# A change to a kernel

A Trainium2 kernel in raw Bass. Each change is traced through the code before it is run; then its result is given, and at the end why.

## The inputs

From the reference program:

~~~python
D_MODEL = 1024
BATCH = 1
SEQ = 256
DEPTH = 2
CHUNK = 64
N_MIXERS = 2
HEAD_SIZE = 64
N_HEADS = D_MODEL // HEAD_SIZE
D_FF = 4 * D_MODEL
CONV_WIDTH = 3
D_DECAY_LORA = 64
D_AAA_LORA = 64
D_MV_LORA = 32
D_GATE_LORA = 160
N_CONV_LAYERS = (DEPTH + 1) // 2
N_RWKV_LAYERS = DEPTH // 2
N_VRES = max(N_RWKV_LAYERS - 1, 0)
N_MOD = 6
NORM_EPS = 1e-6
GN_EPS = 64e-5
Q_BLOCK = 128
HEAD_DIM = 64
A_HEADS = D_MODEL // HEAD_DIM
A_KV_HEADS = 4
IDX_HEADS = 8
IDX_DIM = 64
TOPK_MAX = 256
B_HEADS = D_MODEL // HEAD_DIM
D_FF_2 = 4 * D_MODEL
ROPE_THETA = 10000.0
EPS = 1e-6
N_A = DEPTH // 2
N_B = DEPTH - N_A
A_Q = A_HEADS * HEAD_DIM
A_KV = A_KV_HEADS * HEAD_DIM
A_QI = IDX_HEADS * IDX_DIM
A_IN = A_Q + 2 * A_KV + A_QI + IDX_DIM + IDX_HEADS
A_SPLITS = [A_Q, A_Q + A_KV, A_Q + 2 * A_KV, A_Q + 2 * A_KV + A_QI, A_Q + 2 * A_KV + A_QI + IDX_DIM]
B_QK = B_HEADS * HEAD_DIM
B_KV_IN = 2 * B_QK + B_HEADS
_drawn_inputs = setup_inputs
def setup_inputs(seed=0):
    out = dict(first_inputs(seed))
    for name, value in second_inputs(seed + 1).items():
        if name != "x":
            out[name + "_2"] = value
    return out
def setup_inputs(seed=0):
    import zlib
    import numpy as np
    out = dict(_drawn_inputs(seed))
    spreads = {}
    factors = {'rw_w1': 6.603,
     'rw_w2': 5.769,
     'rw_a0': 2.797,
     'rw_a1': 3.127,
     'rw_a2': 2.884,
     'rw_ln_w': 2.964,
     'rw_ln_b': 4.306,
     'g_kv_2': 29.45,
     'g_attn_b_2': 28.976,
     'g_mlp_2': 4.816,
     'g_final_2': 30.468}
    for name, (base, spread) in spreads.items():
        noise = np.random.default_rng([zlib.crc32(name.encode()), seed]).standard_normal(out[name].shape)
        drawn = base * np.exp(spread * noise) if base else spread * noise
        out[name] = __import__('jax').numpy.asarray(drawn.astype(out[name].dtype))
    for name, factor in factors.items():
        out[name] = (out[name] * factor).astype(out[name].dtype)
    return out
~~~

## The kernel

This version passes the check below. Parts that the changes do not touch are left out, as marked.

~~~python
from contextlib import ExitStack
import concourse.bass as bass
import numpy as np
from concourse import mybir
ALU = mybir.AluOpType
ACT = mybir.ActivationFunctionType
F32 = mybir.dt.float32
F32R = mybir.dt.float32r
AX_X = mybir.AxisListType.X
P = 128
SEQ = 256
D = 1024
KT = D // P
QT = SEQ // P
FF = 4 * D
GROUPS = FF // D
HD = 64
HEADS = D // HD
# ... lines 19 to 27 left out
RD, RA, RG = 64, 64, 160
# ... lines 29 to 42 left out
CONST_COLS, CONST_AT = {}, [0]
# ... lines 44 to 50 left out
def constant_table():
    t = np.zeros((P, N_CONST), np.float32)
    def put(name, a):
        lo, hi = CONST_COLS[name]
# ... lines 55 to 84 left out
def build(nc, A, out):
    with ExitStack() as ctx:
        sems = {}
        def sem(name):
            if name not in sems:
                sems[name] = ctx.enter_context(nc.semaphore(name))
            return sems[name]
# ... lines 92 to 97 left out
        def at(name, shape, off, dt=F32):
            return nc.alloc_sbuf_tensor_at(name, shape, dt, offset=off)
        def new(name, shape, dt=F32):
            return at(name, shape, here(4 * int(np.prod(shape[1:]))), dt)
        FM = [P, KT, SEQ]
# ... lines 103 to 109 left out
        x = new("x", [P, QT, D])
# ... lines 111 to 115 left out
        tmp = new("tmp", FM)
        sq_off = top[0]
        sq = new("sq", FM)
        r_off = [here(FMB) for _ in range(6)]
        scr_off = here(26 * 1024)
# ... lines 121 to 123 left out
        const = [at(f"const{i}", [P, n], o) for i, (n, o) in enumerate(zip(part_cols, const_off))]
# ... lines 125 to 134 left out
        def c_(name):
            lo, hi = CONST_COLS[name]
            i = max(i for i in range(3) if CONST_AT[i] <= lo)
            return const[i][:, lo - CONST_AT[i]:hi - CONST_AT[i]]
        ident, mean_w, ones_w, head_ones, head_mean, rot_w = (c_(n) for n in ("ident", "mean", "ones", "head_ones", "head_mean", "rot"))
# ... lines 140 to 144 left out
        QUERY = (slice(0, P), slice(P, PACK))
        HALF = D // 2
        xs_sq, xs_rw = at("xs_sq", [P, QT, D], sq_off), at("xs_rw", [P, QT, D], r_off[2])
        junk_start, junk_later = at("junk_start", [P, 2, HALF], scr_off), at("junk_later", [P, 2, HALF], act_off[1])
# ... lines 149 to 151 left out
        gate_rows = [at(f"gate_row{i}", [P, D], o) for i, o in enumerate((sq_off + 4096, scr_off + 20 * 1024, sq_off + 4096, r_off[0]))]
        final_row, out_row = at("final_row", [P, D], r_off[0] + 4096), at("out_row", [P, D], r_off[0])
        vec_in = at("vec_in", [P, 3, P], scr_off + 8192)
        ada_off = act_off + [tmp_off] + r_off[0:5]
        ada_buf = [at(f"ada_buf{i}", [P, 2, D], o) for i, o in enumerate(ada_off)]
# ... lines 157 to 159 left out
        b_gate = at("b_gate", FM, scr_off + 16 * 1024)
        PADT = SEQ + 2
        u_pad = at("u_pad", [P, KT, PADT], scr_off)
        conv_y = at("conv_y", [P, 2, SEQ], scr_off + 8320)
        zf = [at(f"zf{i}", [P, 2, SEQ], scr_off + 12 * 1024 + 2048 * i) for i in range(2)]
        relu_b = [at(f"relu{i}", [P, 2, SEQ], scr_off + 16 * 1024 + 2048 * i) for i in range(2)]
        up_sum = [at(f"up_sum{i}", [P, 2, SEQ], scr_off + 16 * 1024 + 2048 * i) for i in range(2)]
        RW = [at(f"rw{i}", FM, r_off[i]) for i in range(6)]
        rw_r, rw_k, rw_v, rw_c, rw_a, rw_kk = RW
        lora1 = at("lora1", [P, KT, RD + RA + RG], scr_off)
# ... lines 170 to 177 stand in the diff
        ka_mix, ss_inv = at("ka_mix", FM, act_off[2]), at("ss_inv", FM, act_off[3])
        neg_ka = small[:, 40:48]
        rms_fin, rms_both, rms_square = (small[:, 48 + 2 * i:50 + 2 * i] for i in range(3))
        ss_f = small[:, 54:58].rearrange("p (a n) -> p a n", a=QT)
        root_row, sin_root, cos_root = (rstd[:, i, :] for i in range(3))
# ... lines 183 to 190 left out
        def scratch_new(name, shape):
            off = scr_off + next_at[1]
# ... lines 193 to 206 left out
        y_wkv, g_wkv = tmp, sq
# ... lines 208 to 214 left out
        vB_tok = at("vB_tok", [P, QT, D], r_off[2])
# ... lines 216 to 223 left out
        f_z = at("f_z", [P, SEQ], scr_off + 10 * 1024)
        f_e = at("f_e", [P, SEQ], scr_off + 11 * 1024)
        f_l = at("f_l", [P, SEQ], scr_off + 16 * 1024)
        f_cum = at("f_cum", [P, SEQ], scr_off + 17 * 1024)
        f_neg = at("f_neg", [P, SEQ], scr_off + 18 * 1024)
        b_f = at("b_f", [P, 1], scr_off + 24 * 1024)
        cum_q = at("cum_q", [P, QT, HEADS], scr_off + 24 * 1024 + 64)
        pair_bias = [at(f"pair_bias{i}", [P, 2, PACK], scr_off + 18 * 1024 + 3072 * i) for i in range(2)]
        pair_logit = [at(f"pair_logit{i}", [P, 2, PACK], r_off[5] + 3072 * i) for i in range(2)]
        pair_probs = [at(f"pair_probs{i}", [P, 2, PACK], scr_off + 3072 * i) for i in range(2)]
        pair_turned = at("pair_turned", [P, 2, 3, P], scr_off + 8192)
        pair_stat = [at(f"pair_stat{i}", [P, 3, QT, 2], scr_off + 11264 + 64 * i) for i in range(2)]
        out_tok = at("out_tok", [P, QT, D], scr_off)
        assert top[0] <= nc.sbuf_usable_end, (top[0], nc.sbuf_usable_end)
        acc = [ctx.enter_context(nc.psum_tensor(f"acc{i}", [P, 2, SEQ], F32)) for i in range(4)]
        un_pair = ctx.enter_context(nc.psum_tensor("un", [P, 2, 2, SEQ], F32))
        side_pair = ctx.enter_context(nc.psum_tensor("side", [P, 2, 2, SEQ], F32))
# ... lines 241 to 246 stand in the diff
                    3: (('bonus', 1),), 4: (('var', 2),), 6: (('bonus', 2),), 7: (('bonus', 3),)}
        GROUP_ACT = {0: (('square', 0),), 1: (('square', 1), ('root', 0)), 3: (('root', 1), ('square', 2)),
                     4: (('shift', 0),), 5: (('shift', 1), ('root', 2)), 7: (('shift', 2),), 9: (('shift', 3),)}
        GROUP_DVE = {0: (('center', 0), ('center', 1)), 1: (('bonus', 0),), 2: (('center', 2),), 3: (('bonus', 1),),
# ... lines 251 to 258 left out
        def cols(w, c0, n=UC, r0=0):
            return [(0, n, w[r0:r0 + D, c0:c0 + n].rearrange("(t p) n -> p t n", p=P))]
# ... lines 261 to 276 left out
        def add_mlp(w1, w2):
            first = len(units)
            for g in range(GROUPS):
                for j in range(UPD):
                    add(cols(w1, g * D + j * UC))
                add_wide(w2, g * D)
            return first
        w_in_a, w_kv = A["w_in_a_2"][0], A["w_kv_b_2"]
        U_CONV_IN = add_dense(A["conv_w_in"][0], 3 * D)
        U_CONV_OUT = add_wide(A["conv_w_out"][0])
        U_MLP = [add_mlp(A["mlp_w1"][0], A["mlp_w2"][0])]
        U_RWK = add_dense(A["rw_w_rkv"][0, 1], D)
        U_RWR = add_dense(A["rw_w_rkv"][0, 0], D)
        U_RWV = add_dense(A["rw_w_rkv"][0, 2], D)
        U_RWO = add_wide(A["rw_w_o"][0])
        U_MLP.append(add_mlp(A["mlp_w1"][1], A["mlp_w2"][1]))
        A_K, A_V, A_QI, A_KI = D, D + 256, D + 512, D + 1024
# ... lines 294 to 302 left out
        U_OA = add_wide(A["w_o_a_2"][0], 0, BY_ROWS)
        U_MLP.append(add_mlp(A["w_up_2"][0], A["w_down_2"][0]))
        U_F = add([(0, HEADS, cols(w_kv, 2 * D, HEADS)[0][2]), (HEADS, 32, cols(w_kv, 0, 32 - HEADS)[0][2])])
# ... lines 306 to 316 left out
        W_HALF = (slice(0, KT // 2), slice(KT // 2, KT))
# ... lines 318 to 342 left out
        const_in, const_b_in, x_loaded, vec_loaded, lora_loaded, bf_loaded = (sem(n) for n in ("const_in", "const_b_in", "x_loaded", "vec_loaded", "lora_loaded", "bf_loaded"))
# ... lines 344 to 399 left out
        for n, step in enumerate(wkv_prepare):
# ... lines 401 to 413 left out
        HEAD = (slice(0, HD), slice(HD, P))
        def pair_banks(p):
            return (acc[0], acc[1]) if p < PAIRS_BESIDE else (un[0], un[1])
        four_banks = (acc[3], acc[2], acc[3], un[0])
# ... lines 418 to 427 left out
        def _(sp):
            sp.dma_start(vec_in[:, 0:2, :], A["vec_table"][0:2 * P].rearrange("(t r) q -> r t q", r=P)).then_inc(vec_loaded, 16)
            sp.dma_start(vec_in[0:N_VEC - 2 * P, 2, :], A["vec_table"][2 * P:]).then_inc(vec_loaded, 16)
            sp.dma_start(const[0][:], A["const_table"][:, CONST_AT[0]:CONST_AT[1]]).then_inc(const_in, 16)
            sp.dma_start(x[:], A["x"][0].rearrange("(a p) d -> p a d", p=P)).then_inc(x_loaded, 16)
            def load_unit(u):
                if u >= NSTAGE:
                    sp.wait_ge(lo_made, 2 * (u - NSTAGE + 1))
                for lo, hi, src in units[u]:
                    sp.dma_start(stage_wide[u % NSTAGE] if u in wide else stage[u % NSTAGE][:, :, lo:hi], src).then_inc(landed[u % NSTAGE], 32 // len(units[u]))
            def load_piece(k):
                if k >= ADA_ONCE + ADA_RING:
                    sp.wait_ge(ada_used, k - ADA_RING + 1)
                sp.dma_start(ada_buf[ada_slot(k)][:], ada_src(k)).then_inc(ada_landed[ada_slot(k) - ADA_ONCE], 16)
            def row_of(vec):
                return A["vec_table"][vec:vec + KT].rearrange("t q -> (t q)").unsqueeze(0).to_broadcast([P, D])
            for k in range(ADA_FIRST):
                if k == ADA_FIRST - 1:
                    load_unit(0)
                sp.dma_start(ada_buf[ada_slot(k)][:], ada_src(k)).then_inc(ada_first_landed[k], 16)
            for u in range(1, NU):
                if u == U_MLP[0] + 8:
                    sp.dma_start(const[1][:], A["const_table"][:, CONST_AT[1]:CONST_AT[2]]).then_inc(sem("const_mid_in"), 16)
                    sp.wait_ge(sem("x_ready"), x_done(N_MLP0))
                    for (lo, hi, _), name in zip(LORA_COLS, ("rw_w1", "rw_a1", "rw_g1")):
                        sp.dma_start(lora1[:, :, lo:hi], A[name][0].rearrange("(t p) n -> p t n", p=P)).then_inc(sem("lora1_loaded"), 16)
                if u == U_RWK + NSTAGE:
                    sp.wait_ge(sem("x_ready"), x_done(N_RW))
# ... lines 456 to 462 stand in the diff
                    sp.dma_start(final_row[:], row_of(VEC_FINAL)).then_inc(sem("final_row_in"), 16)
                if u == U_MLP[3] + UPD:
                    sp.wait_ge(sem("x_ready"), x_done(N_MLP3))
                    sp.dma_start(out_row[:], row_of(VEC_GFIN)).then_inc(sem("out_row_in"), 16)
                if u == U_F:
                    sp.wait_ge(sem("x_ready"), x_done(N_MLP2))
                    sp.dma_start(b_f[:], A["b_f_2"].unsqueeze(0).to_broadcast([P // HEADS, HEADS])).then_inc(bf_loaded, 16)
# ... lines 470 to 473 left out
                elif u > NSTAGE and u + 8 < N_ADA:
                    load_piece(u + 8)
            out_v = out[0].rearrange("(a p) d -> p a d", p=P)
            for k, (a, n) in enumerate(pieces(N_CONV)):
                sp.wait_ge(sem("out_made"), k + 1)
                sp.dma_start(x_piece(out_v, a, n), x_piece(out_tok, a, n)).then_inc(sem("stored"), 16)
            sp.wait_ge(sem("stored"), 16 * 4)
        tp_done, x_ready = sem("tp_done"), sem("x_ready")
        sq_ready, ss_summed, log_done, root_ready, rms_ready = (sem(n) for n in ("sq_ready", "ss_summed", "log_done", "root_ready", "rms_ready"))
        xs_low_made, xs_high_made, turned, first_done = (sem(n) for n in ("xs_low_made", "xs_high_made", "turned", "first_done"))
        row_done, row_out, out_made, final_made = (sem(n) for n in ("row_done", "row_out", "out_made", "final_made"))
        scaled_made, sq_f_ready, both_ready, square_ready, root_row_done, root_row_out, tables_made = (
# ... lines 486 to 492 stand in the diff
        g_done, gk_done, tok_done, tok_out, inv_ready, lak_ready, end_ready = (
            sem(n) for n in ("g_done", "gk_done", "tok_done", "tok_out", "inv_ready", "lak_ready", "end_ready"))
        xn_read, nm_ready, t1_done, t1_out, dx_done = (sem(n) for n in ("xn_read", "nm_ready", "t1_done", "t1_out", "dx_done"))
        rhs_done, rhs_out, u_done, u_out, y_done, y_out, s_done, state_ready = (
# ... lines 497 to 509 left out
        def _(pool):
# ... lines 511 to 519 left out
            for lo, hi, which in LORA_COLS:
                mu = vecT[:, VEC_MU + 8 * which:VEC_MU + 8 * which + 8].unsqueeze(2).to_broadcast([P, KT, hi - lo])
                G.tensor_tensor(lora1_mu[:, :, lo:hi], lora1[:, :, lo:hi], mu, ALU.mult).then_inc(lora1_scaled, 1)
# ... lines 523 to 529 left out
            def build_bk(s):
                pool.wait_ge(sem("exp_ready"), 2 * s + 2)
                pool.wait_ge(tok_done, 2 * s)
                t = slice(2 * s, 2 * s + 2)
# ... lines 534 to 537 left out
            def build_ar(s):
                if s >= 2:
                    pool.wait_ge(y_done, CHUNKS * (s - 1))
                t = slice(2 * s, 2 * s + 2)
# ... lines 542 to 546 left out
            def gate_products(s):
                t = slice(2 * s, 2 * s + 2)
                spread = lambda vec: vecT[:, vec + 2 * s:vec + 2 * s + 2].unsqueeze(2).to_broadcast([P, 2, SEQ])
                link(G.tensor_tensor(rw_c[:, t, :], rw_r[:, t, :], rw_k[:, t, :], ALU.mult))
                G.tensor_tensor(rw_c[:, t, :], rw_c[:, t, :], spread(VEC_RK), ALU.mult).then_inc(rk_ready, 1)
                if s == 0:
                    pool.wait_ge(lora2_out, 20)
# ... lines 554 to 557 left out
            for s in range(SLOTS):
                for j in WKV_LEVELS[1:]:
                    for q in range(2):
# ... lines 561 to 564 left out
                        G.tensor_tensor(n_m[(j - 1) % 2][:, q, :, :], nb_t[s % 2][:, q, :, 0:CHUNK],
                                        level_t[:, j, :].unsqueeze(1).to_broadcast([P, CHUNKS, CHUNK]), ALU.mult).then_inc(nm_ready, 1)
# ... lines 567 to 607 left out
        def _(act):
            A_ = nc.scalar.activation
            def split_half(u, s):
# ... lines 611 to 617 left out
                half = W_HALF[s]
                if u == U_F:
                    A_(four_of(w_hi[u % 2], half), four_times(stage[u % NSTAGE], half), ACT.Copy).then_inc(hi_made, 1)
                    return
                A_(w_hi[u % 2][:, half, 0:n], stage[u % NSTAGE][:, half, 0:n], ACT.Copy).then_inc(hi_made, 1)
# ... lines 623 to 645 left out
            def norm_root(n, a):
                act.wait_ge(ss_summed, QT * n + a + 1)
                A_(ss_log[:, a:a + 1], ss_all[:, a:a + 1], ACT.Ln, bias=eps_norm, scale=1.0 / D).then_inc(log_done, 1)
                act.wait_ge(log_done, QT * n + a + 1)
                A_(root[:, a:a + 1], ss_log[:, a:a + 1], ACT.Exp, scale=-0.5).then_inc(root_ready, 1)
            def scale_high(n, a):
                if n in TURNED:
                    act.wait_ge(rms_ready, QT * n + a + 1)
                    A_(x_piece(xs_of(n), a, 1), x_piece(x, a, 1), ACT.Copy, scale=rms[:, a:a + 1]).then_inc(xs_high_made, 1)
# ... lines 655 to 679 left out
            def both_roots(n):
                act.wait_ge(ss_summed, QT * n + QT)
                A_(ss_log, ss_all, ACT.Ln, bias=eps_norm, scale=1.0 / D).then_inc(log_done, QT)
                act.wait_ge(log_done, QT * n + QT)
                A_(root, ss_log, ACT.Exp, scale=-0.5).then_inc(root_ready, QT)
            def tiles_high(n, tiles, dst, gain_):
                for t in tiles:
# ... lines 687 to 691 left out
                    A_(dst[:, t, :], raw_tile(t), ACT.Copy, scale=gain_[:, t:t + 1]).then_inc(h_hi_made, 1)
# ... lines 693 to 717 left out
            def norm_split(n, gain_, shift, later=None):
                base = H_BASE[n]
                for t in range(KT):
# ... lines 721 to 726 left out
                    A_(h_hi[:, t, :], tmp[:, t, :], ACT.Copy).then_inc(h_hi_made, 1)
                if later is not None:
                    split(later)
            def row_copy(r, low, high):
                act.wait_ge(row_done, r + 1)
                A_(gate_rows[r][:, 0:HALF], flat(low), ACT.Copy)
                A_(gate_rows[r][:, HALF:D], flat(high), ACT.Copy).then_inc(row_out, 1)
            def z_split(zc, j):
                act.wait_ge(zf_ready, zf_count(zc))
                A_(z_hi[:, 2 * j:2 * j + 2, :], zf[zc % 2][:], ACT.Copy).then_inc(z_hi_made, 1)
            def evac(u, v, dst, scale=1.0):
                act.wait_ge(unit_done, u + 1)
                A_(dst, un[v % 2][:], ACT.Copy, scale=scale).then_inc(un_free, 1)
            def mlp(m, n_next, gain_next=None):
                u, v, zc = U_MLP[m], V_MLP[m], Z_MLP[m]
                for g in range(GROUPS):
                    for j in range(UPD):
# ... lines 744 to 747 left out
                        else:
                            act.wait_ge(unit_done, uu + 1)
                            A_(up_sum[j % 2][:], up_pair[j % 2][:, :, 1, :], ACT.Copy).then_inc(low_copied, 1)
# ... lines 751 to 753 left out
                        else:
# ... lines 755 to 757 left out
                            if m == 0:
                                copy_set(ada_set_copied_at(S_MLP + 2 * UPD * g + j))
                                if g == GROUPS - 1:
                                    row_copy(1, stat_ps, misc)
                        if g == 0 and m >= 2:
# ... lines 763 to 766 left out
                            elif j == 2:
# ... lines 768 to 773 left out
                    elif n_next in DEFERRED:
# ... lines 775 to 777 left out
            def copy_set(s):
# ... lines 779 to 783 left out
                A_(ada_row[s % 2][:], ada_sums(s)[:, s % 2, :], ACT.Copy).then_inc(ada_copied, 1)
# ... lines 785 to 793 left out
            for j in range(12):
                if j < 8:
                    dst = (b_gate if j < 4 else tmp)[:, 2 * (j % 4):2 * (j % 4) + 2, :]
# ... lines 797 to 801 left out
                if j == 8:
                    row_copy(0, acc[0], acc[1])
# ... lines 804 to 808 left out
            def mix_split(m):
                act.wait_ge(mix_ready, m + 1)
                A_(mix_dst[m // KT][:, m % KT, :], mixf[:, m % 4, :], ACT.Copy).then_inc(mix_hi, 1)
# ... lines 812 to 814 left out
            for m in range(KT, 2 * KT):
                mix_split(m)
            def wkv_build(s):
                if s:
                    act.wait_ge(built, s)
# ... lines 820 to 834 stand in the diff
                    if n % 2 == 0:
                        act.wait_ge(lora2_done, 2 * half + n // 2 + 1)
                    A_(rw_a[:, t, :], acc[n // 2][:, n % 2, :], ACT.Sigmoid, bias=vecT[:, VEC_A0 + t:VEC_A0 + t + 1]).then_inc(lora2_out, 1)
                    A_(rw_c[:, t, :], acc[2 + n // 2][:, n % 2, :], ACT.Sigmoid, bias=vecT[:, VEC_W0 + t:VEC_W0 + t + 1]).then_inc(lora2_out, 1)
            for j in range(12):
                dst = (rw_k, rw_r, rw_v)[j // 4]
                evac(U_RWK + j, V_RKV + j, dst[:, 2 * (j % 4):2 * (j % 4) + 2, :])
                split(U_RWK + j + 2)
                if j == 3:
                    for m in range(2 * KT, 3 * KT):
# ... lines 845 to 854 stand in the diff
                        A_(tmp[:, 2 * k:2 * k + 2, :], rw_kk[:, 2 * k:2 * k + 2, :], ACT.Square).then_inc(kksq_ready, 1)
                if j == 7:
                    load_tables(6)
                    for k in range(4):
                        s2 = slice(2 * k, 2 * k + 2)
                        act.wait_ge(ss_ready, k + 1)
                        link(A_(sq[:, s2, :], tmp[:, s2, :], ACT.Ln))
                        link(A_(sq[:, s2, :], sq[:, s2, :], ACT.Exp, scale=-0.5))
                        A_(ss_inv[:, s2, :], sq[:, s2, :], ACT.Square).then_inc(ss_root, 1)
# ... lines 864 to 867 left out
                if j == 9:
                    act.wait_ge(cum_ready, 1)
                    act.wait_ge(lora2_done, 8)
                    A_(w_end[:], rw_c[:].rearrange("p t (c s) -> p t c s", c=CHUNKS)[:, :, :, CHUNK - 1], ACT.Exp, scale=-DECAY).then_inc(end_ready, 1)
                    wkv_build(0)
                if j == 10:
                    act.wait_ge(sem("rw_ready"), 1)
                    for k in range(4):
                        act.wait_ge(lora2_done, 4 + k + 1)
                        A_(g_wkv[:, 2 * k:2 * k + 2, :], acc[k][:], ACT.Copy).then_inc(lora2_out, 1)
            def group_step(step, j):
                if step == "square":
                    t = slice(*GN_GROUPS[j])
                    act.wait_ge(yc_ready, j + 1)
                    A_(rw_kk[:, t, :], y_wkv[:, t, :], ACT.Square).then_inc(ycsq_ready, 1)
                elif step == "root":
                    t = slice(*GN_GROUPS[j])
# ... lines 885 to 893 left out
            for slot in range(SLOTS + 1):
                for n, (step, s, j, q) in enumerate(wkv_steps(slot)):
                    if step == "gram":
                        act.wait_ge(g_done, 2 * s + q + 1)
                        act.wait_ge(xn_read, 2 * s + q + 1)
                        A_(v_tok[s % 2][:, q, :, :], half_bank(un[q], 1), ACT.Copy).then_inc(tok_out, 1)
                    elif step == "tok":
                        act.wait_ge(tok_done, 2 * s + q + 1)
                        A_(bk_tok[s % 2][:, q, :, :, :].rearrange("p b c s -> p (b c s)"), flat(un[q]), ACT.Copy).then_inc(tok_out, 1)
                        if q == 1 and s + 1 < SLOTS:
                            wkv_build(s + 1)
                    elif step == "t1":
                        act.wait_ge(t1_done, 10 * s + 2 * (j - 1) + q + 1)
                        A_(t1[:, q, :, :], half_bank(acc[q], 0), ACT.Copy).then_inc(t1_out, 1)
                    elif step == "rhs":
                        act.wait_ge(rhs_done, CHUNKS * s + j + 1)
                        A_(wkv_rhs[:], two_pairs(stat_ps), ACT.Copy).then_inc(rhs_out, 1)
                    elif step == "u":
                        act.wait_ge(u_done, CHUNKS * s + j + 1)
                        A_(wkv_u[:], two_pairs(stat_ps, P), ACT.Copy).then_inc(u_out, 1)
                    for group in GROUP_ACT.get(n, ()) if slot == SLOTS else ():
                        group_step(*group)
            def rw_split(j):
# ... lines 917 to 920 left out
                A_(z_hi[:, 2 * j:2 * j + 2, :], rw_k[:, 2 * j:2 * j + 2, :], ACT.Copy).then_inc(z_hi_made, 1)
# ... lines 922 to 956 left out
            def four_high(b, j):
                act.wait_ge(pv_done, b + 2 * j + 2)
                A_(z_hi[:, 2 * j:2 * j + 2, :], four_banks[j][:], ACT.Copy).then_inc(z_hi_made, 1)
            def rope_load(u, v, r, n, scale=1.0, signal=None):
# ... lines 961 to 963 left out
                A_(rope_in[r % 2][:, 0:n, :], un[v % 2][:, 0:n, :], ACT.Copy, scale=scale).then_inc(signal or un_free, 1)
# ... lines 965 to 971 left out
            def score_relus(qt):
                act.wait_ge(score_done, qt + 1)
                for n in range(IDX_HEADS // 2):
# ... lines 975 to 977 left out
                    A_(score_r[n % 2][:, :, 0:KEYS[qt]], acc[n][:, :, 0:KEYS[qt]], ACT.Relu).then_inc(score_relu, 1)
# ... lines 979 to 988 left out
            for j in range(KV_HEADS):
                src = kA_fm[HD * (j % 2):HD * (j % 2) + HD, j // 2, :]
                A_(k_dup[0:HD, j, :], src, ACT.Copy)
                A_(k_dup[HD:P, j, :], src, ACT.Copy).then_inc(kdup_ready, 1)
# ... lines 993 to 1019 left out
            A_(root_row, flat(acc[0])[:, 0:SEQ], ACT.Copy).then_inc(root_row_out, 1)
# ... lines 1021 to 1033 left out
            for m in range(1, B_BESIDE - 1):
                split(U_F + m + 2)
                if m in (3, 4):
                    for r in range(4):
                        act.wait_ge(f_bcast, m - 2)
                        A_(cum_k[:, 8 * (m - 3) + 2 * r:8 * (m - 3) + 2 * r + 2, :], acc[r][:], ACT.Copy).then_inc(cumk_ready, 1)
# ... lines 1040 to 1066 left out
        def _(dve):
# ... lines 1068 to 1074 left out
            def split_half(u, s):
# ... lines 1076 to 1079 left out
                half = W_HALF[s]
# ... lines 1081 to 1099 left out
            def scale_low(n, a):
                for lo, hi in ((0, HALF),) if a == 0 else ((0, HALF // 2), (HALF // 2, HALF)):
                    V.tensor_scalar(xs_of(n)[:, a, lo:hi], x[:, a, lo:hi], rms[:, a:a + 1], None, ALU.mult).then_inc(xs_low_made, 1)
# ... lines 1103 to 1124 left out
            def tiles_low(n, tiles, hi, lo, gain_):
                for t in tiles:
                    dve.wait_ge(h_hi_made, H_BASE[n] + h_lows(n, t, hi is z_hi))
                    V.scalar_tensor_tensor(out=lo[:, t, :], in0=raw_tile(t), scalar=gain_[:, t:t + 1], in1=hi[:, t, :].bitcast(F32),
                                           op0=ALU.mult, op1=ALU.subtract).then_inc(h_lo_made, 1)
            def norm_split(n, gain_, shift, later=None):
                base = H_BASE[n]
                def full(t):
                    dve.wait_ge(turned, KT * TURNED.index(n) + t + 1)
                    V.tensor_scalar(tmp[:, t, :], turned_tile(t), gain_[:, t:t + 1], shift[:, t:t + 1], ALU.mult, ALU.add).then_inc(full_made, 1)
                full(0)
                for t in range(KT):
# ... lines 1137 to 1139 left out
                    V.tensor_tensor(h_lo[:, t, :], tmp[:, t, :], h_hi[:, t, :].bitcast(F32), ALU.subtract).then_inc(h_lo_made, 1)
# ... lines 1141 to 1283 left out
            V.tensor_copy(c_rep[:], c_silu.unsqueeze(2).to_broadcast([P, KT, 32])).then_inc(rep_ready, 1)
# ... lines 1285 to 1307 left out
            for j in range(12):
                if j < 8:
                    split(U_CONV_IN + j + 2)
                else:
# ... lines 1312 to 1315 left out
                    V.tensor_tensor(u_pad[:, t0:t0 + 2, 2:PADT], un[(V_CONV + j) % 2][:], tmp[:, t0:t0 + 2, :], ALU.mult).then_inc(un_free, 1)
# ... lines 1317 to 1347 left out
            def mix_low(m):
                hi, lo = mix_dst[m // KT]
# ... lines 1350 to 1352 left out
                V.tensor_tensor(lo[:, m % KT, :], mixf[:, m % 4, :], hi[:, m % KT, :].bitcast(F32), ALU.subtract).then_inc(mix_lo, 1)
            for t in range(KT):
# ... lines 1355 to 1357 left out
                V.tensor_scalar(sq[:, t, 0:1], tmp[:, t, 0:1], -1.0, None, ALU.mult).then_inc(xx_ready, 1)
# ... lines 1359 to 1370 left out
            for j in range(12):
# ... lines 1372 to 1382 left out
                if j == 5:
                    dve.wait_ge(lora2_out, 16)
# ... lines 1385 to 1388 left out
                if j == 6:
                    for k in range(4):
                        dve.wait_ge(ss_done, k + 1)
                        V.tensor_scalar(tmp[:, 2 * k:2 * k + 2, :], acc[k][:], 1e-24, None, ALU.max).then_inc(ss_ready, 1)
                if j == 8:
                    dve.wait_ge(ss_ready, 4)
# ... lines 1395 to 1422 left out
            def keep_y(s, c):
                dve.wait_ge(y_done, CHUNKS * s + c + 1)
                V.tensor_copy(y_wkv[:, 2 * s:2 * s + 2, CHUNK * c:CHUNK * (c + 1)], two_pairs(misc, P)).then_inc(y_out, 1)
            for slot in range(SLOTS + 1):
                for n, (step, s, j, q) in enumerate(wkv_steps(slot)):
# ... lines 1428 to 1437 left out
                    elif step == "tok":
                        dve.wait_ge(gk_done, 2 * s + q + 1)
                        V.tensor_tensor(nk_t[s % 2][:, q, :, :], bank4(acc[2 + q]), bc4(c_("masks"), CHUNKS), ALU.mult).then_inc(lak_ready, 1)
                    elif step == "dx":
# ... lines 1442 to 1447 left out
                        V.tensor_tensor(x_, late(flat(acc[2 + q])[:, 2 * P:4 * P], j), x_, ALU.add).then_inc(inv_ready, 1)
# ... lines 1449 to 1554 left out
            V.tensor_tensor(cos_root, c_("cos"), flat(acc[0])[:, 0:SEQ], ALU.mult).then_inc(tables_made, 1)
# ... lines 1556 to 1643 left out
        def _(pe):
            MM = nc.tensor.matmul
# ... lines 1646 to 1732 left out
            def turn_raw(n, tiles):
                half = 2 if tiles[0] == 0 else 4
                if n == N_A:
                    pe.wait_ge(scaled_made, half)
                else:
                    pe.wait_ge(x_ready, x_done(n) - 4 + half)
# ... lines 1739 to 1795 left out
            def mlp(m, n):
                u, v, zc = U_MLP[m], V_MLP[m], Z_MLP[m]
                for g in range(GROUPS):
# ... lines 1799 to 1812 left out
                    if m == 0 and g == GROUPS - 1:
                        pe.wait_ge(ada_added, ADA_SETS)
                        row_of_columns(1, mods[0][:, 40:48], stat_ps, misc)
# ... lines 1816 to 1825 left out
            for i, n in enumerate((P, P, N_VEC - 2 * P)):
                ins = nc.tensor.transpose(flat0[:, P * i:P * i + n], vec_in[0:n, i, :], ident[0:n, 0:n])
# ... lines 1828 to 1833 left out
            for j in range(12):
# ... lines 1835 to 1837 left out
                if j == 8:
                    pe.wait_ge(ada_added, 3)
                    row_of_columns(0, mods[0][:, 16:24], acc[0], acc[1])
# ... lines 1841 to 1845 left out
            pe.wait_ge(row_out, 2)
            keep_warm(V_RKV, 3)
            turn_first(N_RW)
            def lora1_products(t):
                if t == 0:
# ... lines 1851 to 1870 stand in the diff
            def mix_done(m0):
                def ready(kt):
                    if m0 == 0:
                        lora1_products(kt)
                    pe.wait_ge(mix_lo, m0 + kt + 1)
                return ready
            for j in range(12):
# ... lines 1878 to 1885 stand in the diff
                    for k in range(4):
                        pe.wait_ge(kksq_ready, k + 1)
                        for m in range(2):
                            ins = MM(acc[k][:, m, :], head_ones, tmp[:, 2 * k + m, :], start=True, stop=True)
                        ins.then_inc(ss_done, 1)
                if j == 9:
# ... lines 1892 to 1899 stand in the diff
            pe.wait_ge(un_free, freed(V_RKV + 11))
            def group_step(step, j):
                if step == "bonus":
                    pe.wait_ge(inv_ready, 12 * SLOTS)
                    if j >= 2:
                        pe.wait_ge(bonus_ready, j - 1)
                    pe.wait_ge(rk_ready, j + 1)
                    for m in range(2):
                        ins = MM(bonus_bank[j][:, m, :], head_ones, rw_c[:, 2 * j + m, :], start=True, stop=True)
# ... lines 1909 to 1912 left out
                elif j == 0:
                    pe.wait_ge(inv_ready, 12 * SLOTS)
                for m, t in enumerate(range(*GN_GROUPS[j])):
                    ins = MM(gn_bank[j][:, m, :], head_mean, (y_wkv if step == "mean" else rw_kk)[:, t, :], start=True, stop=True)
                ins.then_inc(gn_mean_done if step == "mean" else gn_var_done, 1)
            def by_head(out_, lhs, rhs, start=True, stop=True):
                for rows in HEAD:
                    ins = MM(out_[rows], lhs[rows], rhs[rows], start=start, stop=stop, skip_group_check=True)
                return ins
            def last_of_y(i, c):
                for m in range(2):
                    ins = by_head(two_pairs(misc, P)[:, m, :], wkv_u[:, m, :], nb_t[i][:, m, c, CHUNK:2 * CHUNK], start=False)
                ins.then_inc(y_done, 1)
            for slot in range(SLOTS + 1):
                for n, (step, s, j, q) in enumerate(wkv_steps(slot)):
# ... lines 1928 to 1930 left out
                    if step == "gram":
# ... lines 1932 to 1938 left out
                        for c in range(CHUNKS):
                            ins = by_head(bank4(acc[q])[:, c, :], b_fm[:, q, c, :], ar[i][:, q, c, :])
# ... lines 1941 to 1944 left out
                        for c in range(CHUNKS):
                            ins = by_head(bank4(acc[2 + q])[:, c, :], k_fm[:, q, c, :], ar[i][:, q, c, :])
                        ins.then_inc(gk_done, 1)
                    elif step == "tok":
# ... lines 1949 to 1954 left out
                    elif step == "t1":
# ... lines 1956 to 1958 left out
                        for c in range(CHUNKS):
                            ins = by_head(half_bank(acc[q], 0)[:, c, :], n_m[(j - 1) % 2][:, q, c, :], xn[:, c, :])
# ... lines 1961 to 2023 left out
            def rot(r, n, v):
# ... lines 2025 to 2027 left out
                MM(misc[:, 0:n, :], rot_w, rope_in[r % 2][:, 0:n, :], start=True, stop=True).then_inc(rot_done, 1)
# ... lines 2029 to 2076 left out
            def index_scores(qt):
# ... lines 2078 to 2081 left out
                for h in range(IDX_HEADS):
                    lo = HD * (h % 2)
# ... lines 2084 to 2092 left out
            def rot_query(j):
                v = V_A + 5 + j
                pe.wait_ge(un_free, freed(v))
                MM(un[v % 2][:], rot_w, rope_in[(ROPE_Q + j) % 2][:], start=True, stop=True).then_inc(rot_done, 1)
# ... lines 2097 to 2166 left out
            def forget_rows(n):
                for m in range(2):
                    for g in range(4):
                        rows, head = slice(32 * g, 32 * g + HEADS), 32 * g + 8 * n + 2 * g + m
# ... lines 2171 to 2242 left out
~~~

## The check

Each version is built for the chip and then run in the instruction-level simulator with its race detector on. The run must end, and the outputs must be finite and agree with the reference within bounds. A version can fail by a data race, a semaphore race, a deadlock, NaN or inf, wrong values, a read of memory that it has not written, or a refusal by the build. The simulator fills memory that was never written with NaN and refuses most reads of bytes that still belong to an earlier tile.

## Change 1, to the kernel above

~~~diff
--- before.py
+++ after.py
@@ -170,8 +170,9 @@
         lora_w2 = at("lora_w2", [P, D], scr_off + 9216)
         lora_a2 = lora_w2
         lora_g2a = at("lora_g2a", [P, D], scr_off + 14336)
-        lora_g2b = at("lora_g2b", [32, D], scr_off + 18432)
-        lora_h = at("lora_h", [P, 4, SEQ], scr_off + 22528)
+        lora_g2b = at("lora_g2b", [P, 2, P], scr_off + 18432)
+        lora_h = at("lora_h", [P, 3, SEQ], scr_off + 22528)
+        lora_tok = at("lora_tok", [P, QT, 3 * P], scr_off)
         lora1_mu = at("lora1_mu", [P, KT, RD + RA + RG], r_off[3])
         LORA_COLS = ((0, RD, 1), (RD, RD + RA, 4), (RD + RA, RD + RA + RG, 5))
         mixf = at("mixf", [P, 4, SEQ], r_off[5])
@@ -241,6 +242,7 @@
         un = [un_pair[:, i, :, :] for i in range(2)]
         stat_ps, misc = side_pair[:, 0, :, :], side_pair[:, 1, :, :]
         up_pair = (un_pair, side_pair)
+        side_row = side_pair[:, :, :, :].rearrange("p i a s -> p i (a s)")
         GN_GROUPS = ((0, 2), (2, 4), (4, 6), (6, 8))
         gn_bank, bonus_bank = acc, (un[0], un[1], un[0], un[1])
         GROUP_PE = {0: (('mean', 0), ('mean', 1)), 1: (('bonus', 0), ('var', 0)), 2: (('var', 1), ('mean', 2)),
@@ -456,7 +458,9 @@
                     sp.dma_start(lora_w2[0:RD, :], A["rw_w2"][0]).then_inc(lora_loaded, 16)
                     sp.dma_start(lora_w2[RD:RD + RA, :], A["rw_a2"][0]).then_inc(lora_loaded, 16)
                     sp.dma_start(lora_g2a[:, :], A["rw_g2"][0, 0:P, :]).then_inc(lora_loaded, 16)
-                    sp.dma_start(lora_g2b[:, :], A["rw_g2"][0, P:RG, :]).then_inc(lora_loaded, 16)
+                    last_g2 = A["rw_g2"][0, P:RG, :].rearrange("r (g i c) -> g r i c", g=4, c=P)
+                    for g in range(4):
+                        sp.dma_start(lora_g2b[32 * g:32 * g + 32, :, :], last_g2[g]).then_inc(lora_loaded, 16)
                 if u == U_MLP[1] + UPD:
                     sp.wait_ge(sem("x_ready"), x_done(N_MLP1))
                     sp.dma_start(const[2][:], A["const_table"][:, CONST_AT[2]:]).then_inc(const_b_in, 16)
@@ -486,7 +490,8 @@
             sem(n) for n in ("scaled_made", "sq_f_ready", "both_ready", "square_ready", "root_row_done", "root_row_out", "tables_made"))
         full_made, h_hi_made, h_lo_made = (sem(n) for n in ("full_made", "h_hi_made", "h_lo_made"))
         zf_ready, z_hi_made, z_lo_made, relu_ready = (sem(n) for n in ("zf_ready", "z_hi_made", "z_lo_made", "relu_ready"))
-        lora1_scaled, lora1_done, lora1_out, lora2_done, lora2_out = (sem(n) for n in ("lora1_scaled", "lora1_done", "lora1_out", "lora2_done", "lora2_out"))
+        lora1_scaled, lora1_done, lora1_out, lora1_turned, lora2_done, lora2_out = (
+            sem(n) for n in ("lora1_scaled", "lora1_done", "lora1_out", "lora1_turned", "lora2_done", "lora2_out"))
         xx_ready, mix_ready, mix_hi, mix_lo = (sem(n) for n in ("xx_ready", "mix_ready", "mix_hi", "mix_lo"))
         ka_mixed, kk0_ready, kksq_ready, ss_done, ss_ready, ss_root = (sem(n) for n in ("ka_mixed", "kk0_ready", "kksq_ready", "ss_done", "ss_ready", "ss_root"))
         cum_ready, exp_ready, built = (sem(n) for n in ("cum_ready", "exp_ready", "built"))
@@ -820,15 +825,17 @@
                 t = slice(2 * s, 2 * s + 2)
                 A_(w_cum[:], rw_c[:, t, :], ACT.Exp, scale=-DECAY).then_inc(exp_ready, 1)
                 A_(w_inv[:], rw_c[:, t, :], ACT.Exp, scale=DECAY).then_inc(exp_ready, 1)
-            def lora1_outs(n):
+            def lora1_outs():
                 act.wait_ge(lora1_done, 1)
-                if n == 0:
-                    A_(lora_h[0:RD, 0, :], stat_ps[0:RD, 0, :], ACT.Tanh).then_inc(lora1_out, 1)
-                elif n == 1:
-                    A_(lora_h[RD:RD + RA, 1, :], stat_ps[RD:RD + RA, 0, :], ACT.Copy).then_inc(lora1_out, 1)
-                else:
-                    A_(lora_h[:, 2, :], stat_ps[:, 1, :], ACT.Sigmoid).then_inc(lora1_out, 1)
-                    A_(lora_h[0:RG - P, 3, :], misc[0:RG - P, 0, :], ACT.Sigmoid).then_inc(lora1_out, 1)
+                A_(lora_tok[:, :, 0:RD], side_row[:, :, 0:RD], ACT.Tanh).then_inc(lora1_out, 1)
+                A_(lora_tok[:, :, RD:P], side_row[:, :, RD:P], ACT.Copy).then_inc(lora1_out, 1)
+                A_(lora_tok[:, :, P:2 * P], side_row[:, :, P:2 * P], ACT.Sigmoid).then_inc(lora1_out, 1)
+                A_(lora_tok[:, :, 2 * P:3 * P].rearrange("p a (g c) -> p a g c", g=4),
+                   side_row[:, :, 2 * P:P + RG].unsqueeze(2).to_broadcast([P, QT, 4, RG - P]), ACT.Sigmoid).then_inc(lora1_out, 1)
+            def lora1_turned_out():
+                act.wait_ge(lora1_turned, 1)
+                A_(lora_h[:, 0:2, :], stat_ps[:, :, :], ACT.Copy).then_inc(lora1_out, 1)
+                A_(lora_h[:, 2, :], misc[:, 0, :], ACT.Copy).then_inc(lora1_out, 1)
             def lora2_outs(half):
                 for n in range(4):
                     t = 4 * half + n
@@ -845,10 +852,11 @@
                         mix_split(m)
                 if j == 0:
                     load_tables(2)
-                    for n in range(3):
-                        lora1_outs(n)
-                if 1 <= j <= 2:
-                    lora2_outs(j - 1)
+                    lora1_outs()
+                if j == 1:
+                    lora1_turned_out()
+                if 2 <= j <= 3:
+                    lora2_outs(j - 2)
                 if j == 5:
                     for k in range(4):
                         act.wait_ge(kk0_ready, k + 1)
@@ -1851,20 +1859,27 @@
                     pe.wait_ge(lora1_scaled, 3)
                 pe.wait_ge(xx_ready, t + 1)
                 turn_next(N_RW, t)
-                for n, (out_, lo, hi) in enumerate(((stat_ps[:, 0, :], 0, P), (stat_ps[:, 1, :], P, 2 * P), (misc[0:RG - P, 0, :], 2 * P, RD + RA + RG))):
-                    MM(out_, lora1[:, t, lo:hi], tmp[:, t, :], start=(t == 0 and n != 1), stop=False, skip_group_check=True)
-                    ins = MM(out_, lora1_mu[:, t, lo:hi], sq[:, t, :], start=False, stop=(t == KT - 1), skip_group_check=True)
+                for a in range(QT):
+                    q = slice(P * a, P * a + P)
+                    MM(side_row[:, a, 0:P + RG], tmp[:, t, q], lora1[:, t, :], start=(t == 0), stop=False, skip_group_check=True)
+                    ins = MM(side_row[:, a, 0:P + RG], sq[:, t, q], lora1_mu[:, t, :], start=False, stop=(t == KT - 1), skip_group_check=True)
                 if t == KT - 1:
                     ins.then_inc(lora1_done, 1)
+            def lora1_turns():
+                pe.wait_ge(lora1_out, 4)
+                for n, to in enumerate((stat_ps[:, 0, :], stat_ps[:, 1, :], misc[:, 0, :])):
+                    for a in range(QT):
+                        ins = nc.tensor.transpose(to[:, P * a:P * a + P], lora_tok[:, a, P * n:P * n + P], ident)
+                ins.then_inc(lora1_turned, 1)
             def lora2_products(half):
                 if half == 0:
-                    pe.wait_ge(lora_loaded, 16 * 4)
-                    pe.wait_ge(lora1_out, 4)
+                    pe.wait_ge(lora_loaded, 16 * 7)
+                    pe.wait_ge(lora1_out, 6)
                 else:
                     pe.wait_ge(lora2_out, 8)
                 for n in range(4):
                     t = 4 * half + n
-                    MM(acc[n // 2][:, n % 2, :], lora_a2[RD:RD + RA, P * t:P * t + P], lora_h[RD:RD + RA, 1, :], start=True, stop=True)
+                    MM(acc[n // 2][:, n % 2, :], lora_a2[RD:RD + RA, P * t:P * t + P], lora_h[RD:RD + RA, 0, :], start=True, stop=True)
                     ins = MM(acc[2 + n // 2][:, n % 2, :], lora_w2[0:RD, P * t:P * t + P], lora_h[0:RD, 0, :], start=True, stop=True)
                     if n % 2:
                         ins.then_inc(lora2_done, 1)
@@ -1878,8 +1893,10 @@
                 free_bank(V_RKV + j)
                 unit(U_RWK + j, un[(V_RKV + j) % 2], ((h_hi, h_lo), (z_hi, z_lo), (h_hi, h_lo))[j // 4],
                      mix_done(KT * (j // 4)) if j % 4 == 0 else None)
-                if 1 <= j <= 2:
-                    lora2_products(j - 1)
+                if j == 1:
+                    lora1_turns()
+                if 2 <= j <= 3:
+                    lora2_products(j - 2)
                 if j == 6:
                     pe.wait_ge(lora2_out, 16)
                     pe.wait_ge(const_mid_in, 16)
@@ -1892,8 +1909,10 @@
                     for t in range(KT):
                         if t % 2 == 0:
                             pe.wait_ge(ss_ready, t // 2 + 1)
-                        MM(acc[t // 2][:, t % 2, :], lora_g2a[:, P * t:P * t + P], lora_h[:, 2, :], start=True, stop=False)
-                        ins = MM(acc[t // 2][:, t % 2, :], lora_g2b[:, P * t:P * t + P], lora_h[0:RG - P, 3, :], start=False, stop=True)
+                        MM(acc[t // 2][:, t % 2, :], lora_g2a[:, P * t:P * t + P], lora_h[:, 1, :], start=(t % 2 == 0), stop=False, skip_group_check=True)
+                    for t in (0, 2, 4, 6, 1, 3, 5, 7):
+                        rows = slice(32 * (t // 2), 32 * (t // 2) + 32)
+                        ins = MM(acc[t // 2][:, t % 2, :], lora_g2b[rows, t % 2, :], lora_h[rows, 2, :], start=False, stop=True, skip_group_check=True)
                         if t % 2:
                             ins.then_inc(lora2_done, 1)
             pe.wait_ge(lora2_out, 20)
~~~

### Trace

1. Hunks in order.
 - Buffers: `lora_g2b` becomes [P,2,P], `lora_h` [P,3,SEQ], new `lora_tok` [P,2,384] at scr_off.
 - `side_row`: a view of `side_pair` as [P,2,512], one bank per first index.
 - DMA: the g2b load is cut into four, on `lora_loaded`.
 - New semaphore `lora1_turned`.
 - ACT: `lora1_outs` writes `lora_tok` from both side banks; `lora1_turned_out` fills `lora_h`; `lora2_outs` moves to j=2,3.
 - PE: `lora1_products` swaps operands so that tokens are output rows; `lora1_turns` is new; `lora2_products` moves to j=2,3, with waits 112 and 6.
 - Gate product: eight g2a matmuls, then eight K=32 g2b matmuls at four row groups.

2. Bytes. `lora_g2b` is 2·128·4 = 1024 bytes, 18432 to 19456. `lora_h` is 3072 bytes, 22528 to 25600, inside the 26624 of scr. `lora_tok` is 3072 bytes, 0 to 3072, over the front of `lora1` (8·288·4 = 9216). Nothing grows past scr.

3. Does `lora_tok` overwrite `lora1` while it is read? The readers are PE and, on Pool, `G.tensor_tensor(lora1_mu...)`. PE passes `pe.wait_ge(lora1_scaled, 3)` before its first product, so Pool has finished. ACT writes only after `act.wait_ge(lora1_done, 1)`, which sits on the last product at t=7. The TensorE page says matmuls complete in program order. Both readers are done.

4. Who else might take scr_off 0..3072 before the transposes read it? The `scratch_new` buffers are placed in left-out lines. Of the printed work, `wkv_build(0)` runs on ACT at j=9, after `lora1_turned_out` at j=1 on the same engine, and `build_bk` waits `exp_ready`. The printed users come later; a left-out early writer cannot be judged.

5. The g2b DMA. `A["rw_g2"][0, P:RG, :]` is [32,1024]; "(g i c)" with g=4, c=128 gives i=2, so block g, i is column 256g+128i, that is tile t=2g+i. The destination is partitions 32g..32g+31. The reader takes `rows = slice(32 * (t // 2), ...)` and `t % 2`: t=0 gives rows 0, index 0; t=5 gives rows 64, index 1; t=7 gives rows 96, index 1. These agree. Loads are 3+4 = 7, so 112 = `16 * 7` is the full total and no partial increments can meet it.

6. `lora1_products`. The stationary operand `tmp[:, t, q]` is [128,128], the moving one `lora1[:, t, :]` is [128,288], the output [128,288] is 1152 bytes in one bank. a=0 is `stat_ps`, a=1 is `misc`. At t=0 each bank gets its own `start=True`, then `sq` with `lora1_mu` accumulates; at t=3 both add; at t=7 both stop and the a=1 one increments. Contraction over features is kept. The column order follows `LORA_COLS`: w 0:64, a 64:128, g 128:288.

7. Are the newly covered parts of `misc` (partitions 32 to 127, columns to 288) in use? The earlier printed user is `row_copy(1, stat_ps, misc)`, reading whole banks; PE waits `row_out` 2 before this. `turn_next(N_RW, t)` runs between products and its target bank lies in left-out lines. Eight [128,256] tiles fill four banks, which suits `acc`, but that is not printed. This stays the unseen place.

8. ACT `lora1_outs`. The first instruction reads [P,2,64] over two banks; the advanced-details page says trn2 lets one instruction read several PSUM banks. The fourth reads columns 256:288, [P,2,1,32] broadcast to [P,2,4,32], into `lora_tok[:, :, 256:384]` of the same shape. All 384 columns are written: 0:64, 64:128, 128:256, 256:384. Four increments result. Tanh, Copy and Sigmoid are the functions used before under `load_tables(2)`.

9. `lora1_turns`. Wait 4 can be met only by those four, since the next two follow `lora1_turned` on the same ACT queue. That wait also frees the side banks for overwriting. Six transposes write `stat_ps[:,0]`, `stat_ps[:,1]` and `misc[:,0]`, each with a=0,1 at columns 0 and 128. Input, identity and output are [128,128] fp32. Then `lora_h[:,0]` holds w on rows 0:64 and a on 64:128; `lora_h[:,1]` holds g 0:128; `lora_h[:,2]` holds g 128:160 four times. The readers `lora_h[0:RD, 0]`, `lora_h[RD:RD + RA, 0]`, `lora_h[:, 1]` and `lora_h[rows, 2]` match, all after `lora1_out` 6.

10. Can the queues lock? At j=0 PE finishes the products and unit 0; ACT evacuates it and writes `lora_tok`. At j=1 PE finishes unit 1, waits 4, turns; ACT evacuates 1, splits unit 3, then waits 1. At j=2 PE waits 6, which ACT gives at j=1. At j=3 PE waits `lora2_out` 8, given at ACT j=2. ACT at j=3 runs `mix_split` for m=16..23 before `lora2_outs(1)`. Does a producer of `mix_ready` wait on `lora2_out` 16 first? The printed DVE wait of 16 stands at j=5. ACT makes its half of later units only after those eight splits, and DVE shares the splitting and frees `mixf` by `mix_low`, so DVE's mixing would have to come before its j=5 split. The mixing lines are left out, but no cycle shows. PE's wait of 16 is at j=6.

11. Are `acc` banks free at the later time? The next user is the `kksq` product, after PE's 16 wait. `lora2_outs` writes `rw_a`, `rw_c`; DVE reads after 16. The order still holds.

12. Gate accumulation. t=0 with start clears all of acc[0]'s bits and writes columns 0:256; t=1 without start finds clear bits and overwrites 256:512, as the PSUM page's first idiom allows. g2b then adds to both halves. Order 0,2,4,6 puts row groups 0,32,64,96 into acc[0..3]; 1,3,5,7 repeats that. Could two row tiles hit one bank at once? Row group 32g always goes to acc[g], so no two different row groups share a bank; the K=32 t=7 product shares row group 96 with t=6.

13. Increments fall at t=1,3,5,7, raising `lora2_done` from 4 to 8. ACT's `4 + k + 1` for k=0 needs 5, when t=0 and t=1 are both complete; k=3 needs 8. Correct.

14. Is partition 96 legal for a K=32 operand? The TensorE page lists starts 0/32/64/96 for the tile position, and both operands start at the same partition. Legal by that rule.

15. Weighing: no printed line fails. The riskiest new access is `lora_tok` over `lora1`, closed by `act.wait_ge(lora1_done, 1)`. What remains are left-out lines: the bank of `turn_next`, scratch users and the mixing order. The forecast is a pass.

Verdict before the run: it passes the check (chance of passing: 85 in 100).

### Result

The version passed the check. It also gave the right result on a Trainium2 chip.

## Why change 1 passed

A near version failed with a data race:

~~~text
PsumBankConflict: PSUM bank conflict (core 0): PE WRITE(acc0) and the earlier PE WRITE(acc0) both use PSUM bank 0, partitions 0-31, and nothing orders them: the earlier instruction is PE instruction #2852 and engine PE is only synchronized with PE instructions through #2751. PSUM collision: two Tensor Engine matmuls from different row tiles (stationary operands at SBUF partitions 0 and 32, tiling mode 32x128) write the same PSUM bank quadrant (partitions 0-127 and 0-127) without ordering. The PE array runs different row tiles of one tiling mode concurrently; on trn2 this is NRT error 1004 (PSUM_COLLISION) at 4 or more fp32 columns per matmul and silently wrong sums at 1-2 columns.
[cut]
~~~

From that version to this one:

~~~diff
--- before.py
+++ after.py
@@ -459,5 +459,5 @@
                     sp.dma_start(lora_w2[RD:RD + RA, :], A["rw_a2"][0]).then_inc(lora_loaded, 16)
                     sp.dma_start(lora_g2a[:, :], A["rw_g2"][0, 0:P, :]).then_inc(lora_loaded, 16)
-                    last_g2 = A["rw_g2"][0, P:RG, :].rearrange("r (i g c) -> g r i c", g=4, c=P)
+                    last_g2 = A["rw_g2"][0, P:RG, :].rearrange("r (g i c) -> g r i c", g=4, c=P)
                     for g in range(4):
                         sp.dma_start(lora_g2b[32 * g:32 * g + 32, :, :], last_g2[g]).then_inc(lora_loaded, 16)
@@ -1907,15 +1907,13 @@
                         ins.then_inc(ss_done, 1)
                 if j == 9:
-                    for half in range(2):
-                        four = range(4 * half, 4 * half + 4)
-                        for t in four:
-                            if t % 2 == 0:
-                                pe.wait_ge(ss_ready, t // 2 + 1)
-                            MM(acc[t // 2][:, t % 2, :], lora_g2a[:, P * t:P * t + P], lora_h[:, 1, :], start=(t % 2 == 0), stop=False, skip_group_check=True)
-                        for t in four:
-                            rows = slice(32 * (t % 4), 32 * (t % 4) + 32)
-                            ins = MM(acc[t // 2][:, t % 2, :], lora_g2b[rows, half, :], lora_h[rows, 2, :], start=False, stop=True, skip_group_check=True)
-                            if t % 2:
-                                ins.then_inc(lora2_done, 1)
+                    for t in range(KT):
+                        if t % 2 == 0:
+                            pe.wait_ge(ss_ready, t // 2 + 1)
+                        MM(acc[t // 2][:, t % 2, :], lora_g2a[:, P * t:P * t + P], lora_h[:, 1, :], start=(t % 2 == 0), stop=False, skip_group_check=True)
+                    for t in (0, 2, 4, 6, 1, 3, 5, 7):
+                        rows = slice(32 * (t // 2), 32 * (t // 2) + 32)
+                        ins = MM(acc[t // 2][:, t % 2, :], lora_g2b[rows, t % 2, :], lora_h[rows, 2, :], start=False, stop=True, skip_group_check=True)
+                        if t % 2:
+                            ins.then_inc(lora2_done, 1)
             pe.wait_ge(lora2_out, 20)
             pe.wait_ge(un_free, freed(V_RKV + 11))
~~~

The weakest place is the last gate product. The stationary operands of its eight K=32 matmuls start at SBUF partitions 0, 32, 64 and 96, which makes four row tiles, and the PE array may run different row tiles concurrently. The PSUM page says different row tiles may not access the same PSUM bank at the same time, and the message states the rule for matmuls from different row tiles of one tiling mode that write the same PSUM bank quadrant without ordering.

`rows = slice(32 * (t // 2), 32 * (t // 2) + 32)` with output `acc[t // 2]` binds each row tile to one bank: row group 32g writes only `acc[g]`. Tiles t=2g and t=2g+1 share both bank and row group, so no two K=32 products from different row tiles meet in a bank.

The near version used `32 * (t % 4)`, so t=0 (partition 0) and t=1 (partition 32) both wrote `acc[0]`, back to back. The message names exactly that: stationary operands at partitions 0 and 32, tiling mode 32x128, both on acc0. The DMA layout follows the choice: "(g i c)" puts tile 2g+i at row group g, index i, as the reader expects.

`start=(t % 2 == 0)` keeps one bit-clearing matmul per bank, so the odd tile overwrites clear columns and then accumulates. This version passed the simulator and gave the right result on a chip.

The trace in hindsight. The forecast was right. Step 12 decided it: "Row group 32g always goes to acc[g], so no two different row groups share a bank".

Recounted: `16 * 7` = 112; `lora_h` ends at 22528 + 3072 = 25600; `lora2_done` goes from 4 to 8.

Steps 4, 7 and 10 rested on left-out lines: scratch users, the bank of `turn_next`, and the mixing order. The pass settles these for the simulator's run, and the chip's right result agrees with it.

To carry over. When a matmul is cut into K=32 products at different partition offsets, list row group against output PSUM bank and quadrant for every product, and check that no bank quadrant is written from two row groups without an order between them.
